# A change to a kernel

A Trainium2 kernel in raw Bass. Each change is traced through the code before it is run; then its result is given, and at the end why.

## The inputs

From the reference program:

~~~python
D_MODEL = 1024
BATCH = 1
SEQ = 256
DEPTH = 1
N_META = 16
BLOCK_Q = 128
EPS = 1e-6
MLA_HEADS = 8
MLA_Q_RANK = 256
MLA_KV_RANK = 256
MLA_NOPE_DIM = 64
MLA_ROPE_DIM = 32
MLA_V_DIM = 64
MLA_QK_DIM = MLA_NOPE_DIM + MLA_ROPE_DIM
ROPE_THETA = 10000.0
DIFF_HEADS = 4
DIFF_HEAD_DIM = 64
DIFF_V_DIM = 2 * DIFF_HEAD_DIM
DIFF_QK_WIDTH = DIFF_HEADS * 2 * DIFF_HEAD_DIM
DIFF_V_WIDTH = DIFF_HEADS * DIFF_V_DIM
NUM_BUCKETS = 32
MAX_DISTANCE = 128
_S1 = MLA_Q_RANK
_S2 = _S1 + MLA_KV_RANK
_S3 = _S2 + MLA_ROPE_DIM
_S4 = _S3 + DIFF_QK_WIDTH
_S5 = _S4 + DIFF_QK_WIDTH
IN_WIDTH = _S5 + DIFF_V_WIDTH
IN_SPLITS = (_S1, _S2, _S3, _S4, _S5)
MIX_WIDTH = MLA_HEADS * MLA_V_DIM + DIFF_V_WIDTH
PEER_HEADS = 8
PEER_N_KEYS = 128
PEER_N_EXPERTS = PEER_N_KEYS * PEER_N_KEYS
PEER_TOPK = 16
PEER_QUERY_DIM = 256
PEER_SUBKEY_DIM = PEER_QUERY_DIM // 2
PEER_CHUNK = 128
MEM_LEN = 256
HEAD_DIM = 64
CONV_CH = D_MODEL // 4
MOBA_WIDTH = D_MODEL // 2
GLA_WIDTH = D_MODEL // 4
def setup_inputs(seed=0):
    out = dict(first_inputs(seed))
    for name, value in second_inputs(seed + 1).items():
        if name != "x":
            out[name + "_2"] = value
    return out
def setup_inputs(seed=0):
    import zlib
    import numpy as np
    out = dict(_drawn_inputs(seed))
    spreads = {}
    factors = {'mla_q_norm': 5.27,
     'mla_kv_norm': 4.521,
     'mla_qk_norm_q': 5.222,
     'mla_qk_norm_k': 5.171,
     'sc_conv_b_2': 6.914,
     'gla_b_gate_2': 8.0,
     'gla_norm_g_2': 4.787,
     'norm_xattn_g_2': 8.0,
     'norm_mem_g_2': 8.0,
     'ffn_conv_b_2': 27.752,
     'norm_ffn_g_2': 8.0}
    for name, (base, spread) in spreads.items():
        noise = np.random.default_rng([zlib.crc32(name.encode()), seed]).standard_normal(out[name].shape)
        drawn = base * np.exp(spread * noise) if base else spread * noise
        out[name] = __import__('jax').numpy.asarray(drawn.astype(out[name].dtype))
    for name, factor in factors.items():
        out[name] = (out[name] * factor).astype(out[name].dtype)
    return out
~~~

## The kernel

This version passes the check below. Parts that the changes do not touch are left out, as marked.

~~~python
from contextlib import ExitStack
import math
import numpy as np
import concourse.bass as bass
from concourse import mybir
F32 = mybir.dt.float32
F32R = mybir.dt.float32r
U32 = mybir.dt.uint32
ALU = mybir.AluOpType
ACT = mybir.ActivationFunctionType
AX = mybir.AxisListType
P = 128
D = 1024
KT = D // P
NQ = 256
N_META = 16
NK = NQ + N_META
EPS = 1e-6
NEG = -1e30
RING = 4
LOADS_AHEAD = RING + 2
QK, NOPE, ROPE, HEADS = 96, 64, 32, 8
DH = 4
LAMBDA_INIT = 0.8 - 0.6 * math.exp(0.0)
BUCKETS, MAX_DIST = 32, 128
FAR = NK - 1
LINE = FAR + NQ + 1
PH, NKEYS, TOPK = 8, 128, 16
EARLY = 64
SOFT_AT = 5
EARLY_G = 32
MH, GH, GDK, GDV, CHUNK = 8, 4, 32, 64, 64
NCH = NQ // CHUNK
XH = 4
FF = 2752
FT = -(-FF // P)
B_MEM = 0
B_IN = B_MEM + 4
B_OUT = B_IN + 17
B_QUERY = B_OUT + KT
B_EARLY = B_QUERY + 4 * PH
B_BESIDE = B_QUERY + 2 * PH + EARLY - EARLY_G
B_V = B_QUERY + 2 * PH + EARLY
B_PEER = B_V + EARLY
B_IN2 = B_PEER + 2 * (NKEYS - EARLY)
B_OUT2 = B_IN2 + 25
B_XQ = B_OUT2 + KT
B_XO = B_XQ + 2
B_FFN = B_XO + 2
N_BLOCKS = B_FFN + 3 * FT
assert N_BLOCKS % RING == 0
PARAMS = {}
# ... lines 53 to 56 left out
N_PARAMS = sum(n for _, n in PARAMS.values())
CONSTS = {}
# ... lines 59 to 61 left out
N_CONSTS = sum(n for _, n in CONSTS.values())
N_CONSTS_KEPT = 2 * 128
def lo_owner(n):
    return "pool" if B_QUERY <= n < B_V or n % 2 == 0 else "dve"
class At:
    def __init__(self, first, i=0, stride=0):
        self.first, self.i, self.stride = first, i, stride
    def plus(self, k):
        return At(self.first + k, self.i, self.stride)
    def mod(self, m):
        assert self.stride % m == 0
        return self.first % m
    def div(self, m):
        assert self.stride % m == 0
        return self.value(self.first // m, self.stride // m)
    def value(self, first=None, stride=None):
        first = self.first if first is None else first
        stride = self.stride if stride is None else stride
        return first + self.i * stride if stride else first
def build(nc, dram):
    ctx = ExitStack()
    with ctx:
        def sb(name, shape, dt=F32):
            return ctx.enter_context(nc.sbuf_tensor(name, shape, dt))
        sems = {}
        def sem(name):
            if name not in sems:
                sems[name] = ctx.enter_context(nc.semaphore(name))
            return sems[name]
# ... lines 91 to 104 left out
        big = sb("big", [P, NKEYS * NQ])
        ps = ctx.enter_context(nc.psum_tensor("ps", [P, 8, 512], F32))
        cursor = [0]
        def area(*shape, rows=P):
            size = int(np.prod(shape))
            a = big[0:rows, cursor[0]:cursor[0] + size]
            cursor[0] += size
            assert cursor[0] <= NKEYS * NQ, cursor[0]
            names = "abcd"[:len(shape)]
            if len(shape) > 1:
                a = a.rearrange(f"p ({' '.join(names)}) -> p {' '.join(names)}", **dict(zip(names, shape)))
            return a
# ... lines 117 to 198 left out
        def rows_of(a):
            return a.rearrange("p a b c -> p (a b) c")
# ... lines 201 to 211 left out
        G = big[:, :].rearrange("p (t e) -> p t e", e=NKEYS)
        def pcol(name, k=0, rows=P):
            return par[0:rows, PARAMS[name][0] + k:PARAMS[name][0] + k + 1]
        def con(name, rows=P, at=None):
            a, n = CONSTS[name]
            if a < N_CONSTS_KEPT:
                return kept[0:rows, a:a + n]
            return at[0:rows, a - N_CONSTS_KEPT:a - N_CONSTS_KEPT + n]
        ident = con("ident")
        E_MODEL, E_QK, E_64, E_SUB, E_ONE = (eps[:, i:i + 1] for i in range(5))
        def x_k(part, k, T):
            return x_op[:, part, k * T:(k + 1) * T]
        def x_all(part, T):
            return x_op[:, part, 0:KT * T]
        def flat2(a):
            return a.rearrange("p a b -> p (a b)")
        def banks(a, n):
            return ps[:, a:a + n, :].rearrange("p a b -> p (a b)")
        scratch = nc.dram_tensor("bias_lines", (DH, P + 1, LINE), F32, kind="Internal").ap()
        mem_store = nc.dram_tensor("mem_store", (P, 4 * NQ), F32, kind="Internal").ap()
        early_store = nc.dram_tensor("early_store", (EARLY, P, NQ), F32, kind="Internal").ap()
        skewed = scratch.rearrange("h p j -> h (p j)")
        M_MEM = 0
        M_IN = M_MEM + 4
        M_OUT = M_IN + 17
        M_QUERY = M_OUT + KT
        M_PEER = M_QUERY + 2 * PH + EARLY
        M_IN2 = M_PEER
        M_OUT2 = M_IN2 + 25
        M_XQ = M_OUT2 + KT
        M_XO = M_XQ + 2
        M_FFN = M_XO + 2
        R_MEM, R_ATTN, R_PEER, R_MIX, R_XATTN, R_FFN, R_FINAL = range(7)
        units = []
        for h in range(HEADS):
            units.append(dict(kind="mla", head=h, keys=NK, out=h))
        for h in range(DH):
            units.append(dict(kind="diff", head=h, map=0, keys=NK, out=None))
            units.append(dict(kind="diff", head=h, map=1, keys=NK, out=HEADS + h))
        for h in range(MH):
            units.append(dict(kind="moba", head=h, keys=NQ, out=HEADS + DH + h))
        for h in range(XH):
            units.append(dict(kind="xattn", head=h, keys=NQ, out=HEADS + DH + MH + h))
        U_MLA, U_DIFF, U_MOBA, U_X = (0, HEADS, HEADS + 2 * DH, HEADS + 2 * DH + MH)
        U_END = U_X + XH
        def walk(a, b):
            for i in range(a, b + 2):
                yield (i if i < b else None, i - 1 if a <= i - 1 < b else None, i - 2 if i - 2 >= a else None)
        def rest_taken(n):
            owner = lo_owner(n.first)
            before = sum(lo_owner(k) == owner for k in range(n.first))
            per = sum(lo_owner(n.first + k) == owner for k in range(n.stride))
            return sem(f"lo_{owner}"), n.value(before + 1, per)
        block = ctx.enter_context(nc.Block())
        @block.sync
        def _(sp):
            sp.dma_start(flat2(mem_t[:, :, :]), dram["mem_t"]).then_inc(sem("mem_loaded"), 16)
            sp.dma_start(par[:, :], dram["params"]).then_inc(sem("par_loaded"), 16)
            def load(n):
                sp.dma_start(raw[:, n.mod(RING), :], dram["blocks"][bass.ds(n.value(), 1)].rearrange("a p c -> p (a c)")
                             ).then_inc(sem(f"raw_loaded{n.mod(RING)}"), 16)
            def next_load(n):
                sp.wait_ge(*rest_taken(n.plus(-RING)))
                load(n)
            def early(w):
                return (w // 2 if w % 2 else None) if w < 4 * PH else w - 2 * PH
            def store(c, m):
                sp.wait_ge(sem("bank_free"), m.value())
                sp.dma_start(early_store[bass.ds(c.value(), 1)].rearrange("a p t -> p (a t)"), a_out[:, c.mod(RING), :]
                             ).then_inc(sem(f"early_stored{c.mod(RING)}"), 16)
# ... lines 282 to 286 left out
            for n in range(B_QUERY // RING * RING, B_EARLY + LOADS_AHEAD):
                next_load(At(n))
                w = n - LOADS_AHEAD - B_QUERY
                if w >= 0 and early(w) is not None:
                    store(At(early(w)), At(M_QUERY + w + 1))
            with sp.Fori(0, (EARLY - 2 * PH) // RING - 1) as i:
# ... lines 293 to 298 left out
            def early_back(c):
                sp.dma_start(a_in[:, c.mod(RING), :], early_store[bass.ds(c.value(), 1)].rearrange("a p t -> p (a t)")
                             ).then_inc(sem(f"early_loaded{c.mod(RING)}"), 16)
# ... lines 302 to 320 left out
            def lo(n):
                pool.wait_ge(sem("hi_done"), n.plus(1).value())
                s = n.mod(RING)
                pool.tensor_tensor(w_lo[:, s, :], raw[:, s, :], w_hi[:, s, :].bitcast(F32), ALU.subtract
                                   ).then_inc(sem("lo_pool"), 1)
            def los(a, b):
                for n in range(a, b):
                    if lo_owner(n) == "pool":
                        lo(At(n))
# ... lines 330 to 356 left out
        def _(act):
            def hi(n):
                s = n.mod(RING)
                act.wait_ge(sem(f"raw_loaded{s}"), n.div(RING) * 16 + 16)
                if n.first >= RING:
                    act.wait_ge(sem("block_used"), n.plus(1 - RING).value())
                act.activation(w_hi[:, s, :], raw[:, s, :], ACT.Copy).then_inc(sem("hi_done"), 1)
            ahead = [0]
            def his(upto):
                while ahead[0] < min(upto, N_BLOCKS):
                    hi(At(ahead[0]))
                    ahead[0] += 1
            def evacuate(n, m, dst, rows=P, T=NQ, scale=1.0):
                act.wait_ge(sem("block_used"), n + 1)
                act.activation(dst, ps[0:rows, m % 2, 0:T], ACT.Copy, scale=scale).then_inc(sem("bank_free"), 1)
            def norm(r, src, T):
                act.activation(sq[:, 0:KT * T], src, ACT.Square).then_inc(sem("rms_squares"), 1)
                act.wait_ge(sem("rms_sum"), r + 1)
                act.activation(rt[:, 0:T], ps[:, 2, 0:T], ACT.Sqrt, scale=1.0 / D, bias=E_MODEL).then_inc(sem("rms_root"), 1)
            def norm_hi(r, T, n):
                act.wait_ge(sem("rms_xf"), r + 1)
                if n:
                    act.wait_ge(sem("block_used"), n)
                act.activation(x_all(0, T), xf[:, 0:KT * T], ACT.Copy).then_inc(sem("rms_hi"), 1)
# ... lines 381 to 463 left out
            def soft(u):
                n = units[u]["keys"]
                act.wait_ge(sem("max_ready"), u + 1)
                for t in range(2):
                    ins = act.activation(scores_sb[:, u % 3, t, 0:n], scores_sb[:, u % 3, t, 0:n], ACT.Exp,
                                         bias=row_max[:, u % 3, t:t + 1], accum_out=row_sum[:, u % 3, t:t + 1])
                ins.then_inc(sem("exp_done"), 1)
            def probs_out(u):
                x, o = units[u], units[u]["out"]
                act.wait_ge(sem("probs_turned"), o + 1)
                if x["keys"] > NQ:
                    act.activation(probs_t[0:N_META, o % 2, 2, :], ps[0:N_META, 1, 0:NQ], ACT.Copy)
                act.activation(flat2(probs_t[:, o % 2, 0:2, :]), ps[:, 6, :], ACT.Copy).then_inc(sem("probs_ready"), 1)
            def head_out(u):
                kind, h, o = units[u]["kind"], units[u]["head"], units[u]["out"]
                act.wait_ge(sem("out_done"), o + 1)
                if kind == "diff":
                    dst, src = o_diff[:, h, :], ps[:, 7, 0:NQ]
                else:
                    rows = slice(64 * (h % 2), 64 * (h % 2) + 64)
                    dst, src = x_k(0, h // 2 + (2 if kind == "moba" else 0), NQ)[rows], ps[rows, 7, 0:NQ]
                act.activation(dst, src, ACT.Copy).then_inc(sem("y_hi"), 1)
            def attention(a, b):
                for s, p, o in walk(a, b):
                    if s is not None:
                        soft(s)
                    if o is not None and units[o]["out"] is not None:
                        head_out(o)
                    if p is not None and units[p]["out"] is not None:
                        probs_out(p)
            attention(U_MLA, U_MOBA)
# ... lines 495 to 510 left out
            def early(c, m):
                act.wait_ge(sem("block_used"), m.plus(B_QUERY - M_QUERY + 1).value())
                if c.first >= RING:
                    act.wait_ge(sem(f"early_stored{c.mod(RING)}"), c.div(RING) * 16)
                act.activation(a_out[:, c.mod(RING), :], ps[:, m.mod(2), 0:NQ], ACT.Gelu).then_inc(sem("bank_free"), 1)
# ... lines 516 to 530 left out
            def beside(i):
                for j in range(RING):
                    hi(At(B_BESIDE + 2 + j, i, RING))
                    early(At(EARLY - EARLY_G + j, i, RING), At(M_PEER - EARLY_G + j, i, RING))
                    for g in range(2 * j, 2 * j + 2):
                        act.wait_ge(sem("g_product"), At(g + 1, i, 8).value())
                        act.activation(big[:, bass.ds(At(512 * g, i, 4096).value(), 512)], ps[:, 2 + g % 2, :],
                                       ACT.Copy).then_inc(sem("g_ready"), 1)
# ... lines 539 to 546 left out
            def chunk(d):
                act.wait_ge(sem("block_used"), d.value(B_PEER + max(2 * d.first, 1), 2 * d.stride))
                act.wait_ge(sem("act_used"), d.plus(EARLY - 1).value())
                act.activation(ge[:, d.mod(2), :], ps[:, d.mod(2), 0:NQ], ACT.Gelu).then_inc(sem("gelu_done"), 1)
# ... lines 551 to 568 left out
            def collect(n):
                act.wait_ge(sem("block_used"), n)
                act.activation(acc_sb[:, 0:2048], banks(4, 4), ACT.Copy).then_inc(sem("sum_out"), 1)
# ... lines 572 to 614 left out
                act.wait_ge(sem("block_used"), B_OUT2 + j + 1)
            act.wait_ge(sem("bank_free"), M_XQ)
            norm(R_XATTN, flat2(res[:, :, :]), NQ)
            norm_hi(R_XATTN, NQ, B_XQ)
            for j in range(2):
                his(B_XQ + j + 3)
                evacuate(B_XQ + j, M_XQ + j, q_x[:, j, :], scale=0.125)
            attention(U_X, U_END)
            his(B_FFN + 2)
            act.wait_ge(sem("bank_free"), M_FFN)
            norm(R_FFN, flat2(res[:, :, :]), NQ)
            norm_hi(R_FFN, NQ, B_FFN)
            def pvar(name, per, k, p):
                return par[:, bass.ds(p.value(PARAMS[name][0] + k + per * p.first, per * p.stride), 1)]
            def taps(p):
                for half, buf in enumerate((conv_a, conv_g)):
                    done = B_FFN + 1 + half if p.first == 0 else B_FFN + 3 * p.first + half
                    act.wait_ge(sem("block_used"), p.value(done, 3 * p.stride))
                    if half == 0 and p.first >= 2:
                        act.wait_ge(sem("act_used"), p.value(NKEYS + p.first - 1))
                    act.activation(buf[:, p.mod(2), :], ps[:, half, 0:NQ], ACT.Identity, scale=pvar("cw", 6, 3 * half + 2, p),
                                   bias=pvar("cb", 2, half, p)).then_inc(sem("tap_done"), 1)
            def silu(p):
                act.wait_ge(sem("bank_free"), p.value(M_FFN + 2 * p.first + 1, 2 * p.stride))
                act.activation(act_a[:, p.mod(2), :], conv_a[:, p.mod(2), :], ACT.Silu).then_inc(sem("silu_done"), 1)
            def tile(p):
                n = At(B_FFN + 3 * p.first + 3, p.i, 3 * p.stride)
                hi(n)
                taps(p)
                hi(n.plus(1))
                silu(p)
                hi(n.plus(2))
            his(B_FFN + 3)
            tile(At(0))
            with act.Fori(0, (FT - 2) // 4) as i:
                for j in range(4):
                    tile(At(1 + j, i, 4))
            taps(At(FT - 1))
            silu(At(FT - 1))
            collect(N_BLOCKS)
            act.wait_ge(sem("res_ready"), 2)
            norm(R_FINAL, flat2(res[:, :, :]), NQ)
            act.wait_ge(sem("rms_xf"), R_FINAL + 1)
            act.dma_start(dram["out"], xf[:, 0:KT * NQ]).then_inc(sem("out_stored"), 16)
            act.wait_ge(sem("out_stored"), 16)
        @block.vector
        def _(dve):
            steps = [0]
            def step(ins):
                steps[0] += 1
                ins.then_inc(sem("dve_step"), 1)
                dve.wait_ge(sem("dve_step"), steps[0])
            def lo(n):
                dve.wait_ge(sem("hi_done"), n.plus(1).value())
                s = n.mod(RING)
                dve.tensor_tensor(w_lo[:, s, :], raw[:, s, :], w_hi[:, s, :].bitcast(F32), ALU.subtract
                                  ).then_inc(sem("lo_dve"), 1)
            ahead = [0]
            def los(upto):
                while ahead[0] < min(upto, N_BLOCKS):
                    if lo_owner(ahead[0]) == "dve":
                        lo(At(ahead[0]))
                    ahead[0] += 1
            def norm(r, src, gain, T, operand=True):
                dve.wait_ge(sem("rms_root"), r + 1)
                step(dve.reciprocal(rb[:, 0:T], rt[:, 0:T]))
                for k in range(KT):
                    ins = dve.scalar_tensor_tensor(out=xf[:, k * T:(k + 1) * T], in0=src[:, k, :], scalar=pcol(gain, k),
                                                   in1=rb[:, 0:T], op0=ALU.mult, op1=ALU.mult)
                ins.then_inc(sem("rms_xf"), 1)
                if operand:
                    dve.wait_ge(sem("rms_hi"), r + 1)
                    dve.tensor_tensor(x_all(1, T), xf[:, 0:KT * T], x_all(0, T).bitcast(F32), ALU.subtract
                                      ).then_inc(sem("rms_x"), 1)
            dve.wait_ge(sem("rel_loaded"), 16)
            dve.tensor_copy(rel_rep, rel_in.unsqueeze(2).to_broadcast([BUCKETS, DH, P])).then_inc(sem("rel_ready"), 1)
            dve.wait_ge(sem("par_loaded"), 16)
            norm(R_MEM, mem_t, "mem", NQ)
            los(4)
            dve.wait_ge(sem("h_loaded"), 16)
            norm(R_ATTN, h_t, "attn", NK)
            l0 = PARAMS["lam"][0]
            dve.tensor_tensor(lam[0:64, 0:2], par[0:64, l0:l0 + 4:2], par[0:64, l0 + 1:l0 + 4:2], ALU.mult
                              ).then_inc(sem("lam_ready"), 1)
            los(B_OUT + 2)
            dve.wait_ge(sem("bank_free"), M_OUT)
            for w, (src, dst, n, gain) in enumerate(((proj[:, 0:2, N_META:NK], cqn, NQ, "qn"), (proj[:, 2:4, :], ckvn, NK, "kvn"))):
                r = (rt, rb)[w][:, 0:n]
                dve.wait_ge(sem("lat_root"), w + 1)
                step(dve.reciprocal(r, r))
                for k in range(2):
                    ins = dve.scalar_tensor_tensor(out=dst[:, k, :], in0=src[:, k, :], scalar=pcol(gain, k), in1=r,
                                                   op0=ALU.mult, op1=ALU.mult)
                ins.then_inc(sem("lat_ready"), 1)
            dve.tensor_copy(k_mla[NOPE:QK], proj[NOPE:QK, 16, :].unsqueeze(1).to_broadcast([ROPE, HEADS, NK])
                            ).then_inc(sem("k_raw"), 1)
            for w, (x, n, gain) in enumerate(((q_mla, NQ, "qkq"), (k_mla, NK, "qkk"))):
                dve.wait_ge(sem("qk_root"), w + 1)
                r = xf[0:QK, 0:HEADS * n]
                step(dve.reciprocal(r, r))
                dve.scalar_tensor_tensor(out=flat2(x), in0=flat2(x), scalar=pcol(gain, rows=QK), in1=r,
                                         op0=ALU.mult, op1=ALU.mult).then_inc(sem("qk_normed"), 1)
                sin = con("sin", QK, cst)[:, NK - n:NK].unsqueeze(1).to_broadcast([QK, HEADS, n])
                dve.wait_ge(sem("qk_turned"), w + 1)
                dve.wait_ge(sem("rope_cos"), w + 1)
                turned = banks(4, 4)[0:QK, :] if w == 0 else banks(2, 5)[0:QK, 0:HEADS * NK]
                step(dve.tensor_tensor(x, turned.rearrange("p (h n) -> p h n", h=HEADS), sin, ALU.mult))
                dve.tensor_tensor(x, x, rope_a[:, :, 0:n], ALU.add).then_inc(sem("qk_ready"), 1)
            for w, (a, dst, n, gain) in enumerate(((4, dqn, NQ, "dq"), (8, dkn, NK, "dk"))):
                dve.wait_ge(sem("d_root"), w + 1)
                r = xf[:, 0:DH * n]
                step(dve.reciprocal(r, r))
                dve.scalar_tensor_tensor(out=dst, in0=proj[:, a:a + DH, NK - n:NK], scalar=pcol(gain),
                                         in1=r.rearrange("p (a b) -> p a b", a=DH), op0=ALU.mult, op1=ALU.mult
                                         ).then_inc(sem("d_ready"), 1)
            for t in range(3):
                rows = min(P, NK - P * t)
                dve.wait_ge(sem("dv_turned"), t + 1)
                dve.tensor_copy(v_diff[0:rows, t, :], ps[0:rows, 6 + t % 2, :]).then_inc(sem("dv_ready"), 1)
            dve.wait_ge(sem("lam_exp"), 1)
            step(dve.tensor_tensor(lam[:, 6:7], lam[:, 5:6], lam[:, 4:5], ALU.subtract))
            step(dve.tensor_scalar(lam[:, 7:8], lam[:, 6:7], -LAMBDA_INIT, None, ALU.add))
            def soft_in(u):
                x = units[u]
                n, b = x["keys"], 2 + 2 * (u % 2)
                s = scores_sb[:, u % 3, :, 0:n]
                src = ps[:, b:b + 2, 0:n]
                dve.wait_ge(sem("scores_done"), u + 1)
                if u >= 3:
                    dve.wait_ge(sem("probs_turned"), sum(1 for v in units[:u - 2] if v["out"] is not None))
                if x["kind"] == "mla":
                    ins = dve.tensor_tensor(s, src, con("mask", at=cst).rearrange("p (t k) -> p t k", t=2), ALU.add)
                elif x["kind"] == "diff":
                    if u == U_DIFF:
                        dve.wait_ge(sem("bias_ready"), 1)
                    ins = dve.tensor_tensor(s, src, bias[:, x["head"]], ALU.add)
                elif x["kind"] == "moba":
                    rel = con("rel", at=cst2).rearrange("p (t k) -> p t k", t=2)
                    ins = dve.scalar_tensor_tensor(out=s, in0=rel, scalar=2.0 ** (-8.0 * (x["head"] + 1) / MH), in1=src,
                                                   op0=ALU.mult, op1=ALU.add)
                else:
                    ins = dve.tensor_copy(s, src)
                ins.then_inc(sem("scores_read"), 1)
                dve.wait_ge(sem("scores_read"), u + 1)
                step(dve.tensor_reduce(row_inv[:, u % 3, :], s, AX.X, ALU.max))
                dve.tensor_scalar(row_max[:, u % 3, :], row_inv[:, u % 3, :], -1.0, None, ALU.mult
                                  ).then_inc(sem("max_ready"), 1)
            def normalise(u):
                x = units[u]
                n, b = x["keys"], u % 3
                dve.wait_ge(sem("exp_done"), u + 1)
                step(dve.reciprocal(row_inv[:, b, :], row_sum[:, b, :]))
                if x["kind"] == "diff" and x["map"] == 1:
                    step(dve.tensor_scalar(row_inv[:, b, :], row_inv[:, b, :], lam[:, 7:8], None, ALU.mult))
                    dve.wait_ge(sem("probs_normed"), u)
                    for t in range(2):
                        ins = dve.scalar_tensor_tensor(out=scores_sb[:, b, t, 0:n], in0=scores_sb[:, b, t, 0:n],
                                                       scalar=row_inv[:, b, t:t + 1], in1=scores_sb[:, (u - 1) % 3, t, 0:n],
                                                       op0=ALU.mult, op1=ALU.add)
                else:
                    for t in range(2):
                        ins = dve.tensor_scalar(scores_sb[:, b, t, 0:n], scores_sb[:, b, t, 0:n],
                                                row_inv[:, b, t:t + 1], None, ALU.mult)
                ins.then_inc(sem("probs_normed"), 1)
            def finish(u):
                x, o = units[u], units[u]["out"]
                if o is None or x["kind"] == "diff":
                    return
                rows = slice(64 * (x["head"] % 2), 64 * (x["head"] % 2) + 64)
                k = x["head"] // 2 + (2 if x["kind"] == "moba" else 0)
                dve.wait_ge(sem("y_hi"), o + 1)
                dve.tensor_tensor(x_k(1, k, NQ)[rows], ps[rows, 7, 0:NQ], x_k(0, k, NQ)[rows].bitcast(F32),
                                  ALU.subtract).then_inc(sem("y_ready"), 1)
            def attention(a, b):
                for s, p, o in walk(a, b):
                    if s is not None:
                        soft_in(s)
                    if p is not None:
                        normalise(p)
                    if o is not None:
                        finish(o)
            attention(U_MLA, U_MOBA)
            dve.wait_ge(sem("sub_root"), 1)
            step(dve.reciprocal(rb_sub, rb_sub))
            dve.scalar_tensor_tensor(out=xf[:, 0:DH * NQ], in0=flat2(o_diff), scalar=pcol("subln"), in1=rb_sub,
                                     op0=ALU.mult, op1=ALU.mult).then_inc(sem("sub_ready"), 1)
            dve.wait_ge(sem("sub_hi"), 1)
            dve.tensor_tensor(x_op[:, 1, 4 * NQ:8 * NQ], xf[:, 0:DH * NQ], x_op[:, 0, 4 * NQ:8 * NQ].bitcast(F32),
                              ALU.subtract).then_inc(sem("y_ready"), 1)
            def add_residual(n, m, dst, src):
                dve.wait_ge(sem("block_used"), n + 1)
                dve.tensor_tensor(dst, ps[:, m % 2, 0:NQ], src, ALU.add).then_inc(sem("bank_free"), 1)
            for k in range(KT):
                los(min(B_OUT + k + 3, B_QUERY))
                add_residual(B_OUT + k, M_OUT + k, res[:, k, :], h_t[:, k, N_META:NK])
            dve.wait_ge(sem("bank_free"), M_QUERY)
            norm(R_PEER, res, "ffn", NQ)
            def top16(src, rest_, vals, idx):
                for half in range(2):
                    at = slice(8 * half, 8 * half + 8)
                    for t in range(2):
                        ins = dve.max(vals(t)[:, at], src(t) if half == 0 else rest_(t))
                    step(ins)
                    for t in range(2):
                        ins = dve.max_index(idx(t)[:, at].bitcast(U32), vals(t)[:, at], src(t) if half == 0 else rest_(t))
                    if half == 0:
                        for t in range(2):
                            ins = dve.match_replace(rest_(t), vals(t)[:, at], src(t), -3.0e38)
                        step(ins)
                return ins
            for j in range(2 * PH):
                dve.wait_ge(sem("key_scores"), j + 1)
                top16(lambda t: ps[:, 2 + j % 2, NKEYS * t:NKEYS * (t + 1)], lambda t: rest[:, t, :],
                      lambda t: top_v[:, t, j, :], lambda t: top_i[:, t, j, :]).then_inc(sem("key_scores_read"), 1)
                if j % 2:
                    h = j // 2
                    dve.wait_ge(sem("key_scores_read"), j + 1)
                    for t in range(2):
                        ins = dve.tensor_tensor(cand[:, t, :].rearrange("p (a b) -> p a b", a=TOPK),
                                                top_v[:, t, j - 1, :].unsqueeze(2).to_broadcast([P, TOPK, TOPK]),
                                                top_v[:, t, j, :].unsqueeze(1).to_broadcast([P, TOPK, TOPK]), ALU.add)
                    step(ins)
                    step(top16(lambda t: cand[:, t, :], lambda t: cand_rest[:, t, :],
                               lambda t: best[:, t, h, :], lambda t: flat[:, t, h, :]))
            dve.tensor_tensor(soft_hk, best_hk, best_hk[:, :, 0:1].to_broadcast([P, 2 * PH, TOPK]), ALU.subtract
                              ).then_inc(sem("soft_in"), 1)
            step(dve.tensor_scalar(ab_u0, flat_u, 4, None, ALU.logical_shift_right))
            step(dve.tensor_scalar(ab_u1, flat_u, 15, None, ALU.bitwise_and))
            step(dve.tensor_copy(ab_f_flat, ab_u_flat))
            step(dve.tensor_copy(top_f.rearrange("p a b c -> p (a b c)"), top_i.rearrange("p a b c -> p (a b c)").bitcast(U32)))
            iota16 = con("iota")[:, 0:TOPK].unsqueeze(1).to_broadcast([P, PH * TOPK, TOPK])
            for half in range(2):
                for t in range(2):
                    hits = hit.rearrange("p a b c -> p (a b) c")
                    step(dve.tensor_tensor(hits, ab_f[:, half, t].rearrange("p a b -> p (a b)").unsqueeze(2).to_broadcast(
                        [P, PH * TOPK, TOPK]), iota16, ALU.is_equal))
                    step(dve.tensor_tensor(hit, hit, top_f[:, t, half:2 * PH:2, :].unsqueeze(2).to_broadcast(
                        [P, PH, TOPK, TOPK]), ALU.mult))
                    ins = dve.tensor_reduce(expert[:, half, t].rearrange("p a b -> p (a b)"), hits, AX.X, ALU.add)
                    step(ins)
            dve.wait_ge(sem("soft_exp"), 1)
            step(dve.tensor_reduce(soft_s.rearrange("p a b -> p (a b)"), soft_hk, AX.X, ALU.add))
            step(dve.reciprocal(soft_s.rearrange("p a b -> p (a b)"), soft_s.rearrange("p a b -> p (a b)")))
            dve.tensor_tensor(soft_hk, soft_hk, soft_s.rearrange("p a b -> p (a b)").unsqueeze(2).to_broadcast(
                [P, 2 * PH, TOPK]), ALU.mult).then_inc(sem("route_ready"), 1)
            dve.wait_ge(sem("route_t_ready"), 3)
            def one_hot(g, j, tok):
                dve.tensor_scalar(one1[:, g, j, :], con("iota"), route_t[:, 0, tok], None, ALU.is_equal)
                return dve.tensor_scalar(one2[:, g, j, :], con("iota"), route_t[:, 1, tok], route_t[:, 2, tok],
                                         ALU.is_equal, ALU.mult)
            for g in range(2):
                for j in range(4):
                    ins = one_hot(g, j, slice(4 * g + j, 4 * g + j + 1))
                ins.then_inc(sem("one_hot_ready"), 1)
            with dve.Fori(1, NQ // 8) as i:
                for g in range(2):
                    dve.wait_ge(sem("g_product"), 2 * i + (g - 1))
                    for j in range(4):
                        ins = one_hot(g, j, bass.ds(8 * i + (4 * g + j), 1))
                    ins.then_inc(sem("one_hot_ready"), 1)
            def split(c, a):
# ... lines 876 to 886 left out
            def early(c):
                dve.wait_ge(sem(f"early_loaded{c.mod(RING)}"), c.div(RING) * 16 + 16)
                split(c, a_in[:, c.mod(RING), :])
                n = At(B_V + 2 + c.first, c.i, c.stride)
                if lo_owner(n.first) == "dve":
                    lo(n)
            def chunk(d):
                dve.wait_ge(sem("gelu_done"), d.plus(1).value())
                split(d.plus(EARLY), ge[:, d.mod(2), :])
# ... lines 896 to 915 left out
            def add_turned(r):
                dve.wait_ge(sem("sum_turned"), r + 1)
                dve.tensor_tensor(flat2(res[:, :, :]), banks(0, 4), flat2(res[:, :, :]), ALU.add).then_inc(sem("res_ready"), 1)
# ... lines 919 to 1009 left out
            def tile(p):
                n = At(B_FFN + 3 * p.first + 3, p.i, 3 * p.stride)
                if n.mod(2):
                    lo(n)
                conv(p)
                if n.plus(1).mod(2):
                    lo(n.plus(1))
                gate(p)
                if n.plus(2).mod(2):
                    lo(n.plus(2))
# ... lines 1020 to 1029 left out
        def _(pe):
            def parts(s, wa, wb, k_hi, k_lo):
                return ((w_hi[:, s, wa:wb], k_hi), (w_hi[:, s, wa:wb], k_lo), (w_lo[:, s, wa:wb], k_hi))
            def arrived(n):
                pe.wait_ge(*rest_taken(n))
            def project(n, m_bank, T=NQ, free=None):
                arrived(n)
                if free is not None:
                    pe.wait_ge(*free)
                for k in range(KT):
                    for j, (w, x) in enumerate(parts(n.mod(RING), k * P, k * P + P, x_k(0, k, T), x_k(1, k, T))):
                        mm = pe.matmul(ps[:, m_bank, 0:T], w, x, start=(k == 0 and j == 0), stop=(k == KT - 1 and j == 2))
                mm.then_inc(sem("block_used"), 1)
            def bank_free(m):
                return (sem("bank_free"), m - 1) if m >= 2 else None
            def projections(n, m, count, T=NQ):
                for j in range(count):
                    project(At(n + j), (m + j) % 2, T, bank_free(m + j))
            def norm(r, T):
                pe.wait_ge(sem("rms_squares"), r + 1)
                for k in range(KT):
                    mm = pe.matmul(ps[:, 2, 0:T], ones[:, :], sq[:, k * T:(k + 1) * T], start=(k == 0), stop=(k == KT - 1))
                mm.then_inc(sem("rms_sum"), 1)
            def operand(r):
                pe.wait_ge(sem("rms_x"), r + 1)
            def spread(b, stationary, src, n, rows=P):
                for a in range(0, n, 512):
                    e = min(n, a + 512)
                    mm = pe.matmul(ps[0:rows, b + a // 512, 0:e - a], stationary, src[:, a:e], start=True, stop=True)
                return mm
# ... lines 1060 to 1068 left out
                mm.then_inc(sem("line_done"), 1)
            operand(R_MEM)
            projections(B_MEM, M_MEM, 4)
            norm(R_ATTN, NK)
            pe.wait_ge(sem("bank_free"), M_IN)
            pe.wait_ge(sem("kept_loaded"), 16)
            for t in range(2):
                for f in range(2):
                    mm = pe.transpose(ps[:, 3, (2 * t + f) * P:(2 * t + f + 1) * P], v_mem_t[:, f, t * P:t * P + P], ident)
            mm.then_inc(sem("v_mem_turned"), 1)
            operand(R_ATTN)
            projections(B_IN, M_IN, 17, NK)
            for w, n in enumerate((NQ, NK)):
                pe.wait_ge(sem("lat_squares"), w + 1)
                for k in range(2):
                    a = w * 2 * NK + k * n
                    mm = pe.matmul(ps[:, 2 + w, 0:n], ones[:, :], sq[:, a:a + n], start=(k == 0), stop=(k == 1))
                mm.then_inc(sem("lat_sum"), 1)
            pe.wait_ge(sem("wu_loaded"), 32)
            pe.wait_ge(sem("lat_ready"), 1)
            pe.wait_ge(sem("line_ready"), DH)
            for h in range(HEADS):
                for k in range(2):
                    mm = pe.matmul(ps[0:QK, 4 + h // 2, (h % 2) * NQ:(h % 2 + 1) * NQ], w_uq[:, k, QK * h:QK * h + QK],
                                   cqn[:, k, :], start=(k == 0), stop=(k == 1))
            mm.then_inc(sem("q_product"), 1)
            pe.wait_ge(sem("lat_ready"), 2)
            for t in range(3):
                rows = min(P, NK - P * t)
                if t == 2:
                    pe.wait_ge(sem("v_ready"), 1)
                for k in range(2):
                    mm = pe.matmul(ps[0:rows, 2 + t % 2, :], ckvn[:, k, P * t:P * t + rows], w_ukv[:, k, 512:1024],
                                   start=(k == 0), stop=(k == 1))
                mm.then_inc(sem("v_product"), 1)
            pe.wait_ge(sem("qk_squares"), 1)
            spread(4, ones[0:QK, 0:QK], sq[0:QK, :], HEADS * NQ, QK).then_inc(sem("qk_sum"), 1)
            pe.wait_ge(sem("qk_root"), 1)
            for w in range(2):
                if w:
                    pe.wait_ge(sem("k_raw"), 2)
                for h in range(4):
                    for k in range(2):
                        a = NOPE * (4 * w + h)
                        mm = pe.matmul(ps[0:NOPE, 4 + h, 0:NK], w_ukv[:, k, a:a + NOPE], ckvn[:, k, :], start=(k == 0), stop=(k == 1))
                mm.then_inc(sem("k_product"), 1)
            pe.wait_ge(sem("qk_normed"), 1)
            pe.wait_ge(sem("k_raw"), 3)
            spread(4, con("rot", QK, cst), flat2(q_mla), HEADS * NQ, QK).then_inc(sem("qk_turned"), 1)
            pe.wait_ge(sem("qk_squares"), 2)
            pe.wait_ge(sem("v_ready"), 3)
            pe.wait_ge(sem("qk_ready"), 1)
            spread(2, ones[0:QK, 0:QK], sq[0:QK, :], HEADS * NK, QK).then_inc(sem("qk_sum"), 1)
            pe.wait_ge(sem("qk_normed"), 2)
            spread(2, con("rot", QK, cst), flat2(k_mla), HEADS * NK, QK).then_inc(sem("qk_turned"), 1)
            pe.wait_ge(sem("qk_ready"), 2)
            for w, n in enumerate((NQ, NK)):
                pe.wait_ge(sem("d_squares"), w + 1)
                if w:
                    pe.wait_ge(sem("d_root"), w)
                spread(2, con("blk64", at=cst), sq, DH * n).then_inc(sem("d_sum"), 1)
            for t in range(3):
                rows = min(P, NK - P * t)
                if t == 2:
                    pe.wait_ge(sem("dv_ready"), 1)
                for h in range(DH):
                    mm = pe.transpose(ps[0:rows, 6 + t % 2, h * P:h * P + P], proj[:, 12 + h, P * t:P * t + rows], ident)
                mm.then_inc(sem("dv_turned"), 1)
            pe.wait_ge(sem("lam_ready"), 1)
            pe.matmul(ps[:, 5, 0:2], ones[0:64, :], lam[0:64, 0:2], start=True, stop=True).then_inc(sem("lam_sum"), 1)
            pe.wait_ge(sem("d_root"), 2)
            pe.wait_ge(sem("d_ready"), 2)
            pe.wait_ge(sem("dv_ready"), 3)
            pe.wait_ge(sem("lam_exp"), 1)
            def scores(u):
                x = units[u]
                h, n, b = x["head"], x["keys"], 2 + 2 * (u % 2)
                if u >= 2:
                    pe.wait_ge(sem("scores_read"), u - 1)
                for t in range(2):
                    c = slice(P * t, P * t + P)
                    half = slice(64 * (h % 2), 64 * (h % 2) + 64)
                    if x["kind"] == "mla":
                        q, k = q_mla[:, h, c], k_mla[:, h, :]
                    elif x["kind"] == "diff":
                        half = slice(64 * x["map"], 64 * x["map"] + 64)
                        q, k = dqn[half, h, c], dkn[half, h, :]
                    elif x["kind"] == "moba":
                        q, k = proj2[half, 6 + h // 2, c], proj2[half, 10 + h // 2, :]
                    else:
                        q, k = q_x[half, h // 2, c], kv_x[half, h // 2, :]
                    mm = pe.matmul(ps[:, b + t, 0:n], q, k, start=True, stop=True)
                mm.then_inc(sem("scores_done"), 1)
            def turn(u):
                o, n = units[u]["out"], units[u]["keys"]
                if o is None:
                    return
                pe.wait_ge(sem("probs_normed"), u + 1)
                if o:
                    pe.wait_ge(sem("probs_ready"), o)
                for t in range(2):
                    for j in range(2):
                        mm = pe.transpose(ps[:, 6, j * NQ + t * P:j * NQ + t * P + P], scores_sb[:, u % 3, t, j * P:j * P + P], ident)
                    if n > NQ:
                        mm = pe.transpose(ps[0:N_META, 1, t * P:t * P + P], scores_sb[:, u % 3, t, NQ:n], ident)
                mm.then_inc(sem("probs_turned"), 1)
            def weigh(u):
                x = units[u]
                o, h, n = x["out"], x["head"], x["keys"]
                if o is None:
                    return
                pe.wait_ge(sem("probs_ready"), o + 1)
                if o:
                    pe.wait_ge(sem("y_hi"), o)
                    pe.wait_ge(sem("y_ready"), min(o, HEADS) if o <= HEADS + DH else HEADS + 1 + u - U_MOBA)
                rows = slice(0, P) if x["kind"] == "diff" else slice(64 * (h % 2), 64 * (h % 2) + 64)
                tiles = 3 if n > NQ else 2
                for t in range(tiles):
                    k = min(P, n - P * t)
                    if x["kind"] == "mla":
                        v = v_mla[0:k, t, 64 * h:64 * h + 64]
                    elif x["kind"] == "diff":
                        v = v_diff[0:k, t, P * h:P * h + P]
                    elif x["kind"] == "moba":
                        v = v_moba[0:k, t, 64 * h:64 * h + 64]
                    else:
                        v = kv_x[0:k, 2 + t, 64 * h:64 * h + 64]
                    mm = pe.matmul(ps[rows, 7, 0:NQ], v, probs_t[0:k, o % 2, t, :], start=(t == 0), stop=(t == tiles - 1))
                mm.then_inc(sem("out_done"), 1)
            def attention(a, b):
                for s, p, o in walk(a, b):
                    if s is not None:
                        scores(s)
                    if o is not None:
                        weigh(o)
                    if p is not None:
                        turn(p)
            attention(U_MLA, U_MOBA)
            pe.wait_ge(sem("sub_squares"), 1)
            spread(2, ones[:, :], sq, DH * NQ).then_inc(sem("sub_sum"), 1)
            pe.wait_ge(sem("y_ready"), HEADS + 1)
            projections(B_OUT, M_OUT, KT)
            norm(R_PEER, NQ)
            operand(R_PEER)
            pe.wait_ge(sem("sub_keys_loaded"), 16)
            def key_scores(j):
                pe.wait_ge(sem("bank_free"), M_QUERY + 2 * j + 1)
                if j >= 2:
                    pe.wait_ge(sem("key_scores_read"), j - 1)
                for t in range(2):
                    mm = pe.matmul(ps[:, 2 + j % 2, NKEYS * t:NKEYS * (t + 1)], q_peer[:, j, P * t:P * t + P], sub_keys[:, j, :],
                                   start=True, stop=True)
                mm.then_inc(sem("key_scores"), 1)
            for j in range(2 * PH):
                for w in range(2 * j, 2 * j + 2):
                    projections(B_QUERY + w, M_QUERY + w, 1)
                key_scores(j)
            projections(B_EARLY, M_QUERY + 4 * PH, B_BESIDE - B_EARLY)
            pe.wait_ge(sem("route_ready"), 1)
            for w in range(3):
                for t in range(2):
                    src = (expert[:, w, t] if w < 2 else soft[:, t]).rearrange("p a b -> p (a b)")
                    mm = pe.transpose(ps[:, 2 + w, P * t:P * t + P], src, ident)
                mm.then_inc(sem("route_turned"), 1)
            pe.wait_ge(sem("route_t_ready"), 3)
            def beside(i, first=False):
                for j in range(RING):
                    m = At(M_PEER - EARLY_G + j, i, RING)
                    project(At(B_BESIDE + j, i, RING), m.mod(2), NQ, (sem("bank_free"), m.plus(-1).value()))
                    for g in range(2 * j, 2 * j + 2):
                        pe.wait_ge(sem("one_hot_ready"), At(g + 1, i, 8).value())
                        if not first or g >= 2:
                            pe.wait_ge(sem("g_ready"), At(g - 1, i, 8).value())
                        for k in range(4):
                            mm = pe.matmul(ps[:, 2 + g % 2, P * k:P * k + P], one1[:, g % 2, k, :], one2[:, g % 2, k, :],
                                           start=True, stop=True)
                        mm.then_inc(sem("g_product"), 1)
            beside(0, True)
            with pe.Fori(1, EARLY_G // RING) as i:
                beside(i)
            def expand(n, b, first, last):
                s = n.mod(RING)
                for t in range(2):
                    x_hi, x_lo = (h_op[:, b, j, P * t:P * t + P] for j in range(2))
                    for half in range(2):
                        c = slice(512 * half, 512 * half + 512)
                        for j, (x, w) in enumerate(((x_hi, w_hi), (x_hi, w_lo), (x_lo, w_hi))):
                            mm = pe.matmul(ps[:, 4 + 2 * t + half, :], x, w[:, s, c], start=(first and j == 0),
                                           stop=(last and j == 2), skip_group_check=True)
                return mm
            def early(c):
                n = At(B_V + c.first, c.i, c.stride)
                arrived(n)
                pe.wait_ge(sem("acts_ready"), c.plus(1).value())
                expand(n, c.mod(2), c.first == 0, False).then_inc(sem("block_used"), 1)
            def chunk(d):
                n = At(B_PEER + 1 + 2 * d.first, d.i, 2 * d.stride)
                project(n, (d.first + 1) % 2, NQ, (sem("gelu_done"), d.value()) if d.first else None)
                arrived(n.plus(1))
                pe.wait_ge(sem("acts_ready"), d.plus(EARLY + 1).value())
                expand(n.plus(1), d.mod(2), False, False).then_inc(sem("block_used"), 1)
            for c in range(RING):
                early(At(c))
            with pe.Fori(0, EARLY // RING - 1) as i:
                for j in range(RING):
                    early(At(RING + j, i, RING))
            pe.wait_ge(sem("bank_free"), M_PEER)
            project(At(B_PEER), 0, NQ)
            for d in range(2):
                chunk(At(d))
            with pe.Fori(0, (NKEYS - EARLY - 4) // 2) as i:
                for d in range(2):
                    chunk(At(2 + d, i, 2))
            chunk(At(NKEYS - EARLY - 2))
            arrived(At(B_IN2 - 1))
            pe.wait_ge(sem("acts_ready"), NKEYS)
            expand(At(B_IN2 - 1), (NKEYS - 1) % 2, False, True).then_inc(sem("block_used"), 1)
            def turn_sum(r):
                pe.wait_ge(sem("sum_out"), r + 1)
                for k in range(KT):
                    for t in range(2):
                        a = (k % 2) * NQ + P * t
                        mm = pe.transpose(ps[:, k // 2, a:a + P], acc_sb[:, 1024 * t + P * k:1024 * t + P * k + P], ident)
                mm.then_inc(sem("sum_turned"), 1)
            turn_sum(0)
            norm(R_MIX, NQ)
            operand(R_MIX)
            projections(B_IN2, M_IN2, 25)
            pe.wait_ge(sem("bank_free"), M_OUT2)
            pe.wait_ge(sem("cst2_loaded"), 32)
            pe.matmul(ps[:, 2, 0:NQ], w_gate, proj2[0:16, 24, :], start=True, stop=True).then_inc(sem("gate_product"), 1)
            for t in range(2):
                for f in range(4):
                    mm = pe.transpose(ps[:, 6 + t, f * P:f * P + P], proj2[:, 14 + f, P * t:P * t + P], ident)
                mm.then_inc(sem("mv_turned"), 1)
            pe.wait_ge(sem("gate_z"), 1)
            pe.wait_ge(sem("gla_end"), 1)
            for n in range(NCH):
                c = slice(CHUNK * n, CHUNK * n + CHUNK)
                for f in range(2):
                    pe.transpose(banks(2, 2)[0:CHUNK, n * 256 + f * P:n * 256 + f * P + P], proj2[:, 20 + f, c], ident)
                mm = pe.transpose(ps[0:CHUNK, 4, n * P:n * P + P], e_end[:, c], ident)
            mm.then_inc(sem("gla_turned"), 1)
            pe.wait_ge(sem("gla_v"), 2)
            pe.wait_ge(sem("gla_qk"), 1)
            pe.wait_ge(sem("mv_ready"), 2)
            for h in range(GH):
                r = slice(GDK * h, GDK * h + GDK)
                for n in range(NCH):
                    c = slice(CHUNK * n, CHUNK * n + CHUNK)
                    mm = pe.matmul(ps[0:CHUNK, 4 + h, c], kd[r, c], qd[r, c], start=True, stop=True)
            mm.then_inc(sem("gla_scores"), 1)
            for n in range(NCH - 1):
                if n >= 2:
                    pe.wait_ge(sem("gla_state"), n - 1)
                pe.matmul(ps[:, n % 2, 0:256], kend_t[:, n, :], v_gla[:, n, :], start=True, stop=True
                          ).then_inc(sem("gla_update"), 1)
            pe.wait_ge(sem("gla_a"), 1)
            pe.wait_ge(sem("gla_state"), NCH - 1)
            for f in range(2):
                for n in range(NCH):
                    c = slice(CHUNK * n, CHUNK * n + CHUNK)
                    pe.matmul(ps[:, 2 + f, c], state[:, n, P * f:P * f + P], qd[:, c], start=True, stop=False,
# ... lines 1332 to 1351 left out
            for b in range(2):
                n = At(B_XO + b)
                arrived(n)
                for f in range(4):
                    for k in range(2):
                        a = (2 * f + k) * P
                        for j, (w, x) in enumerate(parts(n.mod(RING), a, a + P, x_k(0, k, NQ), x_k(1, k, NQ))):
                            mm = pe.matmul(ps[:, 2 * b + f // 2, (f % 2) * NQ:(f % 2 + 1) * NQ], w, x,
                                           start=(k == 0 and j == 0), stop=(k == 1 and j == 2))
                mm.then_inc(sem("block_used"), 1)
            norm(R_FFN, NQ)
            operand(R_FFN)
            def up(p, n):
                for half in range(2):
                    free = (sem("bank_free"), p.value(M_FFN + 2 * p.first - 1 + half, 2 * p.stride)) if p.first else None
                    project(n.plus(half), half, NQ, free)
            def down(p, n, last=False):
                arrived(n)
                pe.wait_ge(sem("acts_ready"), p.value(NKEYS + p.first + 1))
                expand(n, p.mod(2), p.first == 0, last).then_inc(sem("block_used"), 1)
            def tile(p):
                n = At(B_FFN + 2 + 3 * p.first, p.i, 3 * p.stride)
                up(p.plus(1), n)
                down(p, n.plus(2))
# ... lines 1376 to 1383 left out
def constants():
    c = np.zeros((P, N_CONSTS), np.float32)
    def put(name, a):
        c[:a.shape[0], CONSTS[name][0]:CONSTS[name][0] + a.shape[1]] = a
    put("ident", np.eye(P, dtype=np.float32))
    put("blk64", np.kron(np.eye(2), np.ones((64, 64))))
    put("iota", np.tile(np.arange(P), (P, 1)))
# ... lines 1391 to 1420 left out
    def lay(name):
        return np.asarray(a[name], np.float32)
    def tiles(w):
        return w.reshape(KT, P, -1, P).transpose(2, 1, 0, 3).reshape(-1, P, D)
    def pad(w, rows, cols):
        out = np.zeros((rows, cols), np.float32)
        out[:w.shape[0], :w.shape[1]] = w
        return out
    def feature_major(x):
        return np.ascontiguousarray(x.T.reshape(KT, P, -1).transpose(1, 0, 2).reshape(P, -1))
# ... lines 1431 to 1453 left out
    def put(name, v, k=0, twice=False):
        v = np.concatenate([v, v]) if twice else v
        n = -(-v.size // P)
        cols = np.zeros(n * P, np.float32)
        cols[:v.size] = v
        params[:, PARAMS[name][0] + k:PARAMS[name][0] + k + n] = cols.reshape(n, P).T
# ... lines 1460 to 1492 left out
def kernel(**inputs):
    import concourse.bacc as bacc
    from concourse.bass_utils import run_bass_kernel_spmd
    nc = bacc.Bacc("TRN2", target_bir_lowering=False, num_devices=1, dynamic_dma_scratch_size=1024)
    arrays = layout(inputs)
    dram = {name: nc.dram_tensor(name, a.shape, F32, kind="ExternalInput").ap() for name, a in arrays.items()}
    dram["out"] = nc.dram_tensor("out", (P, KT * NQ), F32, kind="ExternalOutput").ap()
    build(nc, dram)
    out = run_bass_kernel_spmd(nc, [arrays], core_ids=[0]).results[0]["out"]
    return np.ascontiguousarray(out.reshape(P, KT, NQ).transpose(2, 1, 0).reshape(1, NQ, D))
~~~

## The check

Each version is built for the chip and then run in the instruction-level simulator with its race detector on. The run must end, and the outputs must be finite and agree with the reference within bounds. A version can fail by a data race, a semaphore race, a deadlock, NaN or inf, wrong values, a read of memory that it has not written, or a refusal by the build. The simulator fills memory that was never written with NaN and refuses most reads of bytes that still belong to an earlier tile.

## Change 1, to the kernel above

~~~diff
--- before.py
+++ after.py
@@ -742,6 +742,8 @@
                 dve.wait_ge(sem("scores_done"), u + 1)
                 if u >= 3:
                     dve.wait_ge(sem("probs_turned"), sum(1 for v in units[:u - 2] if v["out"] is not None))
+                    if units[u - 3]["out"] is None:
+                        dve.wait_ge(sem("probs_normed"), u - 1)
                 if x["kind"] == "mla":
                     ins = dve.tensor_tensor(s, src, con("mask", at=cst).rearrange("p (t k) -> p t k", t=2), ALU.add)
                 elif x["kind"] == "diff":
@@ -1196,9 +1198,10 @@
                     mm = pe.matmul(ps[rows, 7, 0:NQ], v, probs_t[0:k, o % 2, t, :], start=(t == 0), stop=(t == tiles - 1))
                 mm.then_inc(sem("out_done"), 1)
             def attention(a, b):
+                scores(a)
                 for s, p, o in walk(a, b):
-                    if s is not None:
-                        scores(s)
+                    if s is not None and s + 1 < b:
+                        scores(s + 1)
                     if o is not None:
                         weigh(o)
                     if p is not None:
~~~

### Trace

1. The diff, hunk by hunk.
   - Hunk 1, DVE `soft_in(u)`: for `u >= 3`, if `units[u - 3]["out"] is None`, it adds a wait for `probs_normed >= u - 1`. It guards the write of `scores_sb[:, u % 3]`.
   - Hunk 2, PE `attention(a, b)`: `scores(a)` is issued before the loop, and trip s then issues `scores(s + 1)` if `s + 1 < b`. This touches PSUM banks 2 to 5, `scores_done`, and the place of `scores` relative to `weigh` (bank 7) and `turn` (banks 6 and 1).

2. Does each unit get scored exactly once? For `attention(0, 16)`: `scores(0)`, trip 0 gives `scores(1)`, trip 7 gives `scores(8)`, trip 14 gives `scores(15)`, and trip 15 gives none because 16 is not below 16. Trips 16 and 17 have s = None. For units 24 to 27: 24, then 25, 26, 27. The order of `scores_done` is unchanged.

3. Can the early scores overwrite a bank that DVE still reads? `scores(u)` uses `b = 2 + 2 * (u % 2)` and waits for `scores_read >= u - 1`. `scores(2)` writes banks 2 and 3 after count 1, which `soft_in(0)` gives on its PSUM read. `scores(9)` writes banks 4 and 5 after count 8, from `soft_in(7)`. The wait sits inside `scores` and moved with it, so both the overwrite and the bank collision are excluded.

4. Do the first two scores of a call arrive earlier than before? In the old order trip a had neither p nor o, so `scores(a)` was followed directly by `scores(a + 1)`. The new order gives the same pair. The first moved one is `scores(a + 2)`, now ahead of `turn(a)`.

5. Does a cycle form? Trip i on PE is `scores(i+1)`, `weigh(i-2)`, `turn(i-1)`.
   - `scores(i+1)` needs `soft_in(i-1)`, which needs `turn(i-4)` from trip i-3.
   - `turn(i-1)` needs `normalise(i-1)`, which follows `soft_in(i)`. That needs `scores(i)` from trip i-1 and `turn(i-3)` from trip i-2.
   - `weigh(i-2)` needs `probs_out(i-2)`, in ACT trip i-1, which needs `turn(i-2)` from PE trip i-1.
   - ACT `head_out(i-2)` needs `weigh(i-2)`, behind only `scores(i+1)`.

   With i = 5: `scores(6)` needs `scores_read` 5 from `soft_in(4)`, which needs `turn(1)` from trip 2. Every edge points backwards, and the tail trips have fewer waits.

6. What did the old order give silently? Old `scores(u)` followed `turn(u-2)`, so where unit u-2 has an output, `scores_done` u+1 implied `probs_normed >= u - 1`. Now it follows only `turn(u-3)`. Does the slot write lose protection? Take u = 11: its slot 2 was held by unit 8 (diff, map 0, out None). `normalise(9)` reads `scores_sb[:, (u - 1) % 3, ...]`, slot 2. The count of `probs_turned` covers `units[:9]`, eight outputs, none of them unit 9. The Trainium skill, in "VectorE: DVE Perf Modes", says that the DRAIN does not make a same-engine read-after-write safe and that a semaphore removes the stale read; this write after read is likewise closed here by a semaphore. The new line waits for `probs_normed >= 10`, the increment of `normalise(9)`.

7. Could that wait hang? DVE trip 10 runs `soft_in(10)` then `normalise(9)`, before `soft_in(11)` in trip 11. The increment is already issued. For u = 17, unit 14 is None and the wait asks for 16, given by `normalise(15)` in the earlier call. Map-0 units also reach the `probs_normed` increment, so counts equal unit indices plus one.

8. Slots whose former unit has an output: u = 12 reuses unit 9's slot 0. Its last readers are `normalise(9)` and `turn(9)`. `units[:10]` holds nine outputs, so `probs_turned >= 9` includes `turn(9)`, itself behind `probs_normed` 10. For MLA, u = 3 waits for `probs_turned` 1, from `turn(0)`. Both close.

9. The small buffers also have three slots. `row_inv[:, u % 3]` was last read by `normalise(u-3)`, covered in steps 6 and 8. `row_max` was last read by the exp of u-3, and DVE passed `exp_done` u-2 in `normalise(u-3)`. `row_sum` is read by a reciprocal under `step`, before `max_ready` of unit u lets ACT write it.

10. `probs_t[:, o % 2]`: does ACT overwrite it under `weigh`? Output o-2 is passed by `head_out`, waiting on `out_done`, before `probs_out` of o. Bank 6 and bank 1 are held by `probs_ready >= o`, bank 7 by `y_hi` and `y_ready`. None of these drew on `scores_done`.

11. Are the operands of moved scores written? `scores(8)` reads `dqn` and `dkn`, behind `d_ready` 2 ahead of the whole call. `scores(26)` reads `q_x[..., 1, ...]`, evacuated before ACT's last attention call. The PE wait before that call lies in lines 1332 to 1351, left out, so that point is not proved here. Operand shapes and engines are unchanged.

12. Semaphores: `scores_done` may now stand one higher than the value waited for. It is raised only by PE in unit order, and `probs_normed` only by DVE in unit order, so no foreign increment meets a wait.

13. Weighing: no fault is found. The riskiest access is `soft_in(11)` overwriting slot 2 while `normalise(9)` reads it, and `dve.wait_ge(sem("probs_normed"), u - 1)` closes it. The remaining doubt is the unprinted wait before the last attention. The forecast is that the version passes.

Verdict before the run: it passes the check (chance of passing: 90 in 100).

### Result

The version passed the check.

## Why change 1 passed

A near version failed with a data race:

~~~text
RaceCondition: Single-core race (core 0)
WRITE(big) without proper synchronization with prior op READ(big) which is DVE instruction #128, but this WRITE is only synchronized with DVE instructions through #127.
Prior Instruction I-2336 : DVE TensorScalarPtr wait:S[probs_normed]>=9 out=[dt.float32@big_set+7072:[[32768, 128], [1, 272]]] in=[dt.float32@big_set+7072:[[32768, 128], [1, 272]], dt.float32@big_set+10252:[[32768, 128], [1, 1]], dt.float32@big_set+8160:[[32768, 128], [1, 272]]] op0=AluOpType.mult reverse0=False op1=AluOpType.add reverse1=False apply_transpose=False is_tensor_scalar_addr=False is_scalar_tensor_tensor=True is_tensor_tensor_scan=False negate_second_output=False 
[cut]
~~~

From that version to this one:

~~~diff
--- before.py
+++ after.py
@@ -743,4 +743,6 @@
                 if u >= 3:
                     dve.wait_ge(sem("probs_turned"), sum(1 for v in units[:u - 2] if v["out"] is not None))
+                    if units[u - 3]["out"] is None:
+                        dve.wait_ge(sem("probs_normed"), u - 1)
                 if x["kind"] == "mla":
                     ins = dve.tensor_tensor(s, src, con("mask", at=cst).rearrange("p (t k) -> p t k", t=2), ALU.add)
~~~

The change issues `scores(s + 1)` ahead of `weigh` and `turn(p)`. In the passing kernel, `scores(11)` came after `turn(9)`, whose `pe.wait_ge(sem("probs_normed"), u + 1)` asks for 10. So `scores_done` 12 also told DVE that `normalise(9)` had finished.

After the change only `turn(8)` comes before `scores(11)`, and it returns at once because its output is None. The `probs_turned` wait of `soft_in(11)` asks for 8, which units 0 to 7 meet. Slot 2 of `scores_sb` would then be written with nothing to order it after the read of `scores_sb[:, (u - 1) % 3, t, 0:n]`. The added wait for `probs_normed >= 10` orders it.

The near version lacks only that wait. Its message names the reader: `wait:S[probs_normed]>=9` is `normalise(9)` at t = 0. Its output offset 7072 is slot 0, and its second input at 8160 lies 1088 elements, two slots of 544, further on: slot 2. The writer is cut from the message; likely it is the add in `soft_in(11)`.

The deciding rule is the checker's, from the message: on DVE an overwrite needs synchronization with an earlier instruction's read, even though both are on one engine. The VectorE page measures read-after-write without a semaphore, not this write-after-read; its effect on a chip was not run.

The trace in hindsight. The forecast was right. Step 6 decided it: it found that the early `scores` drops the order which `turn(u-2)` had supplied, and named unit 11 over slot 2 against `normalise(9)`, the same reader as in the near version's message. Step 7 showed that the new wait is met by an increment issued earlier. Step 11 rested on left-out lines for the `q_x` wait; the pass settles that doubt in the simulator. Step 10 closed its last point by assertion, and the pass showed no fault there.

To carry over. When a producer is moved earlier on one engine, list what its semaphore also implied through the waits that used to precede it. Check each reader of a rotating slot, including one that reads the previous unit's slot, for a wait that still covers it.
